# A change to a kernel

A Trainium2 kernel in raw Bass. Each change is traced through the code before it is run; then its result is given, and at the end why.

## The inputs

From the reference program:

~~~python
D_MODEL = 1024
BATCH = 1
SEQ = 128
DEPTH = 2
DEC_BATCH = 1
DEC_SEQ = 256
PAST_LEN = 128
GRID_W = 64
N_MIXERS = 2
N_MLSTM_LAYERS = (DEPTH + 1) // 2
N_ATTN_LAYERS = DEPTH // 2
EPS = 1e-6
M_HEADS = 4
M_DQK = D_MODEL // (2 * M_HEADS)
M_DV = D_MODEL // M_HEADS
M_CHUNK = 128
M_CONV_W = 3
M_QK_DIM = 2 * M_HEADS * M_DQK
M_V_DIM = M_HEADS * M_DV
M_IN_DIM = M_QK_DIM + M_V_DIM + M_V_DIM + 4 * M_HEADS
M_F_BIAS_LO = 3.0
M_F_BIAS_HI = 6.0
A_HEADS = 16
A_KV_HEADS = 4
A_HEAD_DIM = D_MODEL // A_HEADS
A_ROPE_AXIS = A_HEAD_DIM // 2
ROPE_THETA = 10000.0
Q_BLOCK = 128
A_QKV_DIM = (A_HEADS + 2 * A_KV_HEADS) * A_HEAD_DIM
P_HEADS = 8
P_NKEYS = 128
P_NEXPERTS = P_NKEYS * P_NKEYS
P_DKEY = 256
P_TOPK = 16
P_TOKEN_BLOCK = 128
kernel_name = 'hybrid_mlstm_gqa_peer_diffusion_step'
~~~

The reference program's inputs, by name, type and shape:

~~~text
x_prompt: float32 [1, 128, 1024]
x_sample: float32 [1, 256, 1024]
state_mlstm_C: float32 [1, 1, 2, 4, 128, 256]
state_mlstm_n: float32 [1, 1, 2, 4, 128]
state_mlstm_m: float32 [1, 1, 2, 4]
cache_attn_k: float32 [1, 1, 4, 128, 64]
cache_attn_v: float32 [1, 1, 4, 128, 64]
c: float32 [1, 1024]
c_ctx: float32 [1024]
ada_w: float32 [2, 1024, 6144]
ada_b: float32 [2, 6144]
norm_g: float32 [2, 2, 1024]
final_g: float32 [1024]
mlstm_w_in: float32 [1, 1024, 3088]
mlstm_conv_w: float32 [1, 3, 1024]
mlstm_conv_b: float32 [1, 1024]
mlstm_gate_b: float32 [1, 16]
mlstm_head_g: float32 [1, 1024]
mlstm_w_out: float32 [1, 1024, 1024]
attn_w_qkv: float32 [1, 1024, 1536]
attn_q_g: float32 [1, 64]
attn_k_g: float32 [1, 64]
attn_w_out: float32 [1, 1024, 1024]
peer_w_q: float32 [2, 1024, 2048]
peer_subkeys: float32 [2, 8, 2, 128, 128]
peer_u: float32 [2, 16384, 1024]
peer_v: float32 [2, 16384, 1024]
~~~

## The kernel

This version passes the check below. Parts that the changes do not touch are left out, as marked.

~~~python
import concourse.bass as bass
from concourse import mybir
from contextlib import ExitStack
import numpy as np
F32 = mybir.dt.float32
U32 = mybir.dt.uint32
ALU = mybir.AluOpType
ACT = mybir.ActivationFunctionType
AX = mybir.AxisListType
P = 128
D = 1024
KC = D // P
EPS = 1e-6
DEPTH = 2
MH, DQK, DV = 4, 128, 256
KSCALE = DQK ** -0.5
AH, AKV, HD = 16, 4, 64
ASCALE = HD ** -0.5
QKV = (AH + 2 * AKV) * HD
PH, NKEYS, TOPK = 8, 128, 16
NSETS = 2 * PH
EXPERTS = NKEYS * NKEYS
SLOTS = PH * TOPK
GS = 2
GROUPS = SLOTS // GS
QUARTERS = 4
QH = PH // QUARTERS
RING = 7
AHEAD = 8
WC = 256
HALF = KC // 2
WRING = 5
BANKS = 6
NEG = -1.0e30
PAIRS = [(0, 1, 16), (1, 3, 8), (4, 4, 3), (8, 8, 1)]
assert all(j < w for i0, n, w in PAIRS for i in range(i0, i0 + n) for j in range(TOPK) if (i + 1) * (j + 1) <= TOPK)
NPAIRS = sum(n * w for _, n, w in PAIRS)
PAIR_STARTS = np.cumsum([0] + [w for _, n, w in PAIRS for _ in range(n)])[:TOPK]
PACK = 64
SIDE_PLACES = [(0, 1, 3, 4, 5), (1, 3, 5), (1, 3, 5), (0, 1, 3, 4, 5), (1, 3, 5), (1, 3, 5)]
BLOCKS = {"P": [0], "S": [1, 2]}
COND = [0, 1, 1]
# ... lines 43 to 49 left out
NSMALL = _at
def plan():
    def norm(l, w, g):
        for b in BLOCKS[g]:
            yield ("NORM", l, w, b)
            yield ("NT", l, w, b)
    def mlstm(g):
        nb = len(BLOCKS[g])
# ... lines 58 to 65 left out
            order = list(range(nb))[::1 - 2 * d]
            for n, b in enumerate(order):
                yield from ((k, g, d, b) for k in ("MLD", "MLW", "MLA", "MLB", "MLE"))
                if n < nb - 1:
                    yield from ((k, g, d, b) for k in ("MLC", "MLK", "MLU"))
        yield ("MLN", g)
        yield from ((k, g, h) for h in range(2) for k in ("MLO", "MLM"))
        yield ("T2", 0, g)
        yield from (("OUT", 0, g, h) for h in range(2))
    def attention(g):
        nb = len(BLOCKS[g])
        yield from norm(1, 0, g)
        yield from (("AQKV", g, h) for h in range(3))
        yield from (("AN", g, b) for b in range(nb))
        yield from (("AT", g, b) for b in range(nb))
        yield from ((k, g, b, kv) for b in range(nb) for kv in range(AKV) for k in ("AS", "AP", "AV"))
        yield ("T2", 1, g)
        yield from (("OUT", 1, g, h) for h in range(2))
    def choice(l, g, b, quarters, queries):
        for q in quarters:
            if queries:
                yield ("PQ", l, g, q)
            yield from ((k, l, g, b, q) for k in ("PS", "PT", "PC", "PG"))
    def cost(s):
        both = "S" in s
        return {"MLQK": 13, "MLV": 13, "MLO": 13, "OUT": 13, "PQ": 13, "AQKV": 13, "AS": 4, "AP": 5, "AV": 5, "MR": 3, "MC": 1}.get(s[0], 0) / (2 - both) \
            or {"MLD": 4, "MLW": 4, "MLA": 4, "MLB": 4, "MLE": 5, "MLC": 3, "MLK": 2, "MLU": 5, "MLG": 5, "MLH": 4, "MLM": 3, "MLN": 10, "PS": 4, "PC": 5, "PG": 7, "PT": 5, "AN": 15, "CONV": 6, "NT": 4}.get(s[0], 6)
    def spread(l, b, steps):
        steps = list(steps)
        total = sum(cost(s) for s in steps)
        done = spent = 0
        chosen = QUARTERS - sum(s[0] == "PG" and (s[1], BLOCKS[s[2]][s[3]]) == (l, b) for s in steps)
        for s in steps:
            upto = min(int((GROUPS - 4) * spent / total), chosen * GROUPS // QUARTERS - AHEAD * (chosen < QUARTERS))
            if upto > done:
                yield ("GROUPS", l, b, done, upto)
                done = upto
            yield s
            spent += cost(s)
            chosen += s[0] == "PG" and (s[1], BLOCKS[s[2]][s[3]]) == (l, b)
        yield ("GATE", l, b)
        yield ("GROUPS", l, b, done, GROUPS)
        yield ("FIN", l, b)
    def cell(kinds, d):
        return [(k, "P", d, 0) for k in kinds]
    def mod(l, q):
        for j in range(4):
            yield ("MR", l, q, j)
            if j:
                yield ("MC", l, q, j - 1)
        yield ("MC", l, q, 3)
    def among(steps, extra):
        steps, extra = list(steps), list(extra)
        done = 0
        for n, s in enumerate(steps):
            yield s
            upto = (n + 1) * len(extra) // len(steps)
            yield from extra[done:upto]
            done = upto
# ... lines 125 to 154 left out
PLAN = list(plan())
FIRST_SCORES = ("PS", 0, "P", 0, 0)
def in_order(who):
    late = {"P": (), "A": ("NT", "MLQK", "MLV", "MLO", "AQKV", "PQ", "OUT", "T2", "PS", "MLB", "MLE", "AS", "MR"),
            "D": ("NT", "MLQK", "MLV", "MLO", "MLM", "AQKV", "PQ", "OUT", "T2", "PS", "MLB", "MLE", "MLU", "MC", "AS", "AP", "AV")}[who]
    order, i = [], 0
    while i < len(PLAN):
        if PLAN[i][0] in late and PLAN[i + 1][0] == "GROUPS":
# ... lines 163 to 175 left out
    nb = len(BLOCKS[s[1]]) if len(s) > 1 and s[1] in ("P", "S") else 0
# ... lines 177 to 217 left out
    def cols(w, first, n, per):
        return [(w[first + j], per * (j + 1) - 1) for j in range(n)]
# ... lines 220 to 237 left out
EARLY = WRING + 2 * RING * GS
# ... lines 239 to 242 left out
        for src, last in weight_tiles(s, A):
# ... lines 244 to 251 left out
ACT_ENDS = ("INIT", "CONV")
IDLE = {"P": ("INIT", "MLK", "NORM", "CONV", "MLN", "MLM", "PT", "PC", "PG", "AN", "FIN", "YOUT", "CACHE"), "A": ("MC", "MLH", "MLK", "MLM", "PT", "PC", "OUT", "FIN", "AP", "AV"),
        "D": ("INIT", "MR", "MLQK", "MLO", "PQ", "AQKV", "T2", "CACHE", "GATE", "FG")}
def dve_ends(s):
    return s[0] in ("MLV", "MLH", "MLE", "MLN", "MLM", "OUT", "PT", "PC", "PG", "AN", "FIN", "YOUT", "NORM") \
        or (s[0] == "MC" and s[2] in (1, 4) and s[3] == 3)
def needed(i, who):
    s = PLAN[i]
    def after(*kinds):
        return max(j for j in range(i) if PLAN[j][0] in kinds) + 1
# ... lines 262 to 283 left out
    if s[0] == "NT" and who == "P":
        return PLAN.index(("NORM", *s[1:])) + 1
    if s[0] in ("MR", "MC"):
        return after("INIT")
    if s[0] == "MLO" and who == "P":
        return after("NT")
    if s[0] == "OUT":
        return after("T2")
    if s[0] == "PS" and who != "D":
        return after("PQ")
    if s[0] == "AS" and who == "P":
        return after("AT")
    if s[0] == "GATE" and who == "P":
        return PLAN.index(("MC", s[1], 5, 3)) + 1
    if s[0] == "FG" and who == "P":
        return after("INIT")
    return i
DIAGS = [(ring, j) for j in range(GS) for ring in range(RING) if j < GS - 1 or not all(ring in p for p in SIDE_PLACES)]
def has_side(order, ring):
    return ring in SIDE_PLACES[order]
def side_sums(n):
    return sum(has_side(g // GROUPS, g % RING) for g in range(n))
def trunk(nc, A, O):
    ctx = ExitStack()
    with ctx:
        def sb(name, shape, dt=F32):
            return ctx.enter_context(nc.sbuf_tensor(name, shape, dt))
        def sem(name):
            return ctx.enter_context(nc.semaphore(name))
# ... lines 313 to 329 left out
        st = sb("st", [P, 240])
        ARENA = 8220
        arena = sb("arena", [P, ARENA])
        def cst(name):
            a, n = SMALL[name]
            return small[:, a:a + n]
# ... lines 336 to 341 left out
        w_gate = cst("w_gate").rearrange("p (k n) -> p k n", k=KC)
        def area(at, *shape):
            n = 1
            for v in shape:
                n *= v
            assert at + n <= ARENA, (at, shape)
            a = arena[:, at:at + n]
            if len(shape) == 2:
                a = a.rearrange("p (a b) -> p a b", b=shape[1])
            if len(shape) == 3:
                a = a.rearrange("p (a b c) -> p a b c", b=shape[1], c=shape[2])
            return a, at + n
        xn, at = area(0, D)
        raw, _ = area(at, KC, 2 * P + 2)
        hm, _ = area(at, 2, D)
# ... lines 357 to 360 left out
        W = xn[:, 0:512].rearrange("p (h n) -> p h n", n=P)
        WT = xn[:, 512:1024].rearrange("p (h n) -> p h n", n=P)
        Nn = sb("Nn", [P, MH, DV + 1])
        Nflat = Nn[:].rearrange("p a b -> p (a b)")
        gbc = Nflat[:, 0:D]
        final_gain = hT[:].rearrange("p a b -> p (a b)")[:, 0:D]
        def normed(s):
            return xb[:, 1, :] if s[1:3] == (0, 0) and s[3] > 0 else xn
        qkv, at = area(D, 2, QKV)
        qTa, at = area(at, AH // 2, 2 * P)
        kTa, at = area(at, AKV, 3 * P)
        kdup, at = area(at, AKV, 2, HD)
        vc = Nflat[:, 0:AKV * HD].rearrange("p (v n) -> p v n", n=HD)
        sq20 = area(D + 2 * QKV, 20 * HD)[0]
        prA = [hT[:].rearrange("p a b -> p (a b)")[:, i * 3 * P:(i + 1) * 3 * P] for i in range(4)]
        qTp, at = area(D, NSETS, 2 * P)
        sc, at = area(at, NSETS, NKEYS)
        cand, at = area(at, PH // 2, TOPK * TOPK)
        top1 = Nflat[:, 0:256].rearrange("p (s k) -> p s k", k=TOPK)
        i1f = Nflat[:, 256:512].rearrange("p (s k) -> p s k", k=TOPK)
        topc = Nflat[:, 512:640].rearrange("p (s k) -> p s k", k=TOPK)
        pij = Nflat[:, 640:896].rearrange("p (a s) -> p a s", a=2)
        i1u = xn[:, 0:256].bitcast(U32).rearrange("p (s k) -> p s k", k=TOPK)
        posu = xn[:, 256:384].bitcast(U32).rearrange("p (s k) -> p s k", k=TOPK)
        piju = xn[:, 384:640].bitcast(U32).rearrange("p (a s) -> p a s", a=2)
        e12 = xn[:, 640:896].rearrange("p (a s) -> p a s", a=2)
        def cols(a, n):
            return st[:, a:a + n]
        ssq, ms, sd, rstd = (cols(i * 20, 20) for i in range(4))
# ... lines 390 to 399 left out
        def cell(g, d):
            if (g, d) != ("P", 1):
                return (W, WT, Cst, rall, nMp, t12, ae, dww, dw)
            second = [side[:, 8 * i:8 * i + n] for i, n in enumerate((4, 4, 8, 8, 8, 8))]
            return (hm[:, 1, 0:512].rearrange("p (h n) -> p h n", n=P), hm[:, 1, 512:1024].rearrange("p (h n) -> p h n", n=P),
                    va[:, 1], *second)
        def weighed_keys(g, d):
            return diag[:].rearrange("p a b -> p (a b)")[:, 512 * d:512 * d + 512].rearrange("p (h n) -> p h n", n=P) if g == "P" else W
        def shared(g, d):
            return 0 if g == "P" else d
# ... lines 410 to 413 left out
        acc = ctx.enter_context(nc.psum_tensor("acc", [P, D], F32))
        banks = [ctx.enter_context(nc.psum_tensor(f"bank{i}", [P, 512], F32)) for i in range(BANKS)]
# ... lines 416 to 419 left out
        tile_full = sem("tile_full")
        act_freed, dve_freed = sem("act_emptied_tile"), sem("dve_emptied_tile")
        freed = {"A": act_freed, "D": dve_freed}
        act_step, dve_step = sem("act_step"), sem("dve_step")
        act_chain, dve_chain = sem("act_chain"), sem("dve_chain")
        zeroed = sem("zeroed")
        squares, mean_sq, root = sem("squares"), sem("mean_sq"), sem("root")
# ... lines 427 to 435 left out
        sum_read, y_done, stored = sem("sum_read"), sem("y_done"), sem("stored")
        def places(who):
            owner, seen = [], {}
            place = {"first": 0, "chain": 0}
# ... lines 440 to 444 left out
                held += {"MLD": 1, "MLW": len(psum_tiles(s)) - 1, "MLA": shared - 1, "MLC": len(psum_tiles(s)), "MLK": shared - 1}.get(s[0], 0)
# ... lines 446 to 450 left out
            def begin(i):
                place["first"] = before[i][0]
                s = PLAN[i]
                if s[0] in (*IDLE[who], "GROUPS") or (s[0] == "PS" and who == "A" and s[4]) \
                        or (s[0] == "MLU" and who == "A" and s[1] == "S") \
                        or (s[0] in ("MLD", "MLB", "MLE") and who == "A" and s[1] == "P"):
                    return 0, 0, 0, 0, 0
                counts = before[needed(i, who)]
                return (0, counts[1], 0, 0, 0) if s[0] == "PS" and who == "P" else counts
            def of(step):
                return before[PLAN.index(step)][0] - place["first"]
            def tile(j):
                return banks[(place["first"] + j) % BANKS]
            def full(j):
                return place["first"] + j + 1
            def by(j):
                return freed[owner[place["first"] + j][0]]
            def emptied(j):
                return owner[place["first"] + j][1]
            def next_of(sem, k=1):
                key = id(sem)
                seen[key] = seen.get(key, 0) + k
                return seen[key]
            def one():
                place["chain"] += 1
                return 1
            def noted():
                return place["chain"]
            return begin, of, tile, full, by, emptied, next_of, one, noted
        def weight_place(i):
            if i < WRING:
                return wt[:, i, :]
            row, half = divmod(i - WRING, 2)
            return rows[:, row, half * HALF * WC:(half + 1) * HALF * WC]
        def tok(b):
            return slice(b * P, (b + 1) * P)
        GORDER = [(0, 0), (0, 1), (0, 2), (1, 0), (1, 1), (1, 2)]
# ... lines 488 to 491 left out
            def straight(g0, g1):
                for g in range(g0, g1):
                    n = base + g
                    body(order, n, g * GS, n % RING, n // RING, g, False)
# ... lines 496 to 510 left out
        def _(sp):
            sp.dma_start(small[:], A["small"]).then_inc(inputs_in, 16)
            for n, (src, place, turn, free) in enumerate(loads):
                if n == 4:
                    sp.dma_start(x[:, 0, :], A["x_prompt"][0]).then_inc(prompt_in, 16)
                if n == EARLY:
                    sp.dma_start(x[:, 1:3, :], A["x_sample"][0].rearrange("(b p) n -> p b n", p=P)).then_inc(sample_in, 16)
                if free:
                    sp.wait_ge(tile_full, free)
                sp.dma_start(weight_place(place)[:, 0:src.shape[1]], src).then_inc(w_in[place], 16)
# ... lines 521 to 541 left out
            begin, of, tile, full, by, emptied, next_of, one, noted = places("P")
            used = [0]
            def open_tile(j):
                if full(j) > BANKS:
                    pe.wait_ge(by(j - BANKS), emptied(j - BANKS))
                return tile(j)
            def mm(out, lhsT, rhs, start, stop):
                return nc.tensor.matmul(out, lhsT, rhs, start=start, stop=stop)
            def weights():
                halves = loads[used[0]:used[0] + 2]
                used[0] += 2
                seen = [0]
                parts = [weight_place(place).rearrange("p (k n) -> p k n", k=HALF) for _, place, _, _ in halves]
                def part(k, c=slice(0, WC)):
                    if k // HALF >= seen[0]:
                        _, place, turn, _ = halves[seen[0]]
                        seen[0] += 1
                        pe.wait_ge(w_in[place], 16 * turn)
                    return parts[k // HALF][:, k % HALF, c]
                return part
            def product(out, lhs, rhs):
                for k in range(KC):
                    last = mm(out, lhs(k), rhs(k), k == 0, k == KC - 1)
                return last
            def transposes(out, ins):
                for i, a in enumerate(ins):
                    last = nc.tensor.transpose(out[:, i * P:(i + 1) * P], a, ident)
                return last
            def by_token(n_tiles, blocks):
                for j in range(n_tiles):
                    w = weights()
                    for b in range(blocks):
                        t = open_tile(j * blocks + b)
                        product(t[:, 0:WC], lambda k: hT[:, k, tok(b)], lambda k: w(k)).then_inc(tile_full, 1)
            def by_feature(n_tokens):
                for j in range(2):
                    w = weights()
                    for i in range(2):
                        t = open_tile(2 * j + i)
                        product(t[:, 0:n_tokens], lambda k: w(k, slice(i * P, (i + 1) * P)),
                                lambda k: hT[:, k, 0:n_tokens]).then_inc(tile_full, 1)
            def on_all_partitions(j, column):
                for i in range(2):
                    t = open_tile(j + i)
                    for k in range(4):
                        last = mm(t[:, k * P:(k + 1) * P], column(4 * i + k).to_broadcast([P, P]), ident, True, True)
                    last.then_inc(tile_full, 1)
            def add_up(order, n, ring, first):
                pe.wait_ge(diags, n + 1)
                for j in range(GS - has_side(order, ring)):
                    r = ring * GS + j
                    for h in range(2):
                        last = nc.tensor.matmul(acc[:, h * 512:(h + 1) * 512], diag[:, DIAGS.index((ring, j)), :],
                                                rows[:, r, D + h * 512:D + (h + 1) * 512],
                                                start=first and j == 0, stop=True, skip_group_check=True)
                last.then_inc(summed, 1)
            def group(order, n, slot, ring, turn, g, opens):
                if g == 2 and n >= GROUPS:
                    pe.wait_ge(sum_read, n // GROUPS)
                if g is None or g >= 2:
                    add_up(order, n - 2, (ring - 2) % RING, g == 2)
            def last_groups(order, n):
                add_up(order, n - 2, (n - 2) % RING, False)
                add_up(order, n - 1, (n - 1) % RING, False)
# ... lines 606 to 771 left out
        def _(act):
            begin, of, tile, full, by, emptied, next_of, one, noted = places("A")
            sent = {"stored": 0, "state_out": 0}
            def f(out, in_, func, **kw):
                return nc.scalar.activation(out, in_, func, **kw)
            def copy_tile(j, out, n=512, view=None):
                act.wait_ge(tile_full, full(j))
                t = tile(j)[:, 0:n]
                f(out, view(t) if view else t, ACT.Copy).then_inc(act_freed, 1)
            def rsqrt_parts(src, out=xn):
                f(out, src, ACT.Square, accum_out=ssq[:, 0:1]).then_inc(squares, 1)
                act.wait_ge(mean_sq, next_of(mean_sq))
                f(sd[:, 0:1], ms[:, 0:1], ACT.Sqrt).then_inc(root, 1)
            def diagonals(order, n, ring):
                act.wait_ge(weighted, n + 1)
                for j in range(GS - has_side(order, ring)):
                    last = f(diag[:, DIAGS.index((ring, j)), :], ident, ACT.Copy, scale=wv[:, ring, j:j + 1])
                last.then_inc(diags, 1)
            def group(order, n, slot, ring, turn, g, opens):
                if opens and g != 0:
                    diagonals(order, n - 1, (ring - 1) % RING)
                act.wait_ge(dots, n + 1)
                f(act_out[:, ring, :], act_in[:, ring, :], ACT.Gelu).then_inc(gelus, 1)
                if not opens:
                    diagonals(order, n - 1, (ring - 1) % RING)
            def last_groups(order, n):
                diagonals(order, n - 1, (n - 1) % RING)
            def store(out, in_):
                act.dma_start(out, in_).then_inc(stored, 16)
                sent["stored"] += 1
            act.wait_ge(inputs_in, 16)
            for n_entry in in_order("A"):
# ... lines 804 to 883 left out
                elif k in ("MLB", "MLE"):
                    if s[1] == "S":
                        act.wait_ge(act_chain, noted())
                        for i in range(2):
                            h = i + 2 * (k == "MLE")
                            act.wait_ge(tile_full, full(2 * i))
                            t = tile(2 * i)
                            f(Nn[:, h, :], t[:, 0:DV + 1], ACT.Copy, scale=ae[:, h:h + 1]).then_inc(act_freed, 1)
# ... lines 892 to 903 left out
                elif k == "MLN":
                    for b in range(len(BLOCKS[s[1]])):
                        act.wait_ge(mean_sq, next_of(mean_sq))
                        f(sd[:, 0:MH], ms[:, 0:MH], ACT.Sqrt).then_inc(root, 1)
                elif k == "MLO":
                    nb = len(BLOCKS[s[1]])
                    for i in range(2 * nb):
                        act.wait_ge(tile_full, full(i))
                        t = tile(i)
                        out = Nflat[:, i * WC:(i + 1) * WC] if s[1] == "S" else xb[:, 1, (2 * s[2] + i) * WC:(2 * s[2] + i + 1) * WC]
                        f(out, t[:, 0:WC], ACT.Sigmoid).then_inc(act_freed, 1)
                elif k == "T2":
                    _, l, g = s
                    nb = len(BLOCKS[g])
                    for b in range(nb):
                        for i in range(2):
                            act.wait_ge(tile_full, full(2 * b + i))
                            t = tile(2 * b + i)
                            if l == 0:
# ... lines 923 to 939 left out
                elif k == "PG":
                    tc = topc[:, s[4] * QH:(s[4] + 1) * QH, :]
                    act.wait_ge(tops, next_of(tops))
                    for h in range(QH):
                        last = f(tc[:, h, :], tc[:, h, :], ACT.Exp, bias=gsum[:, h:h + 1], accum_out=gsum[:, QH + h:QH + h + 1])
                    last.then_inc(top_exp, 1)
                elif k == "AQKV":
                    _, g, third = s
                    nb = len(BLOCKS[g])
                    for j in range(2):
                        for b in range(nb):
                            c = (2 * third + j) * WC
                            copy_tile(j * nb + b, qkv[:, b, c:c + WC], WC)
                elif k == "AN":
                    _, g, b = s
                    act.wait_ge(mean_sq, next_of(mean_sq))
                    f(sd[:], ms[:], ACT.Sqrt).then_inc(root, 1)
                    if g == "P":
                        act.wait_ge(kv_done, next_of(kv_done))
                        store(O["new_k"][0, 0].rearrange("v t n -> t v n"),
                              qkv[:, 0, AH * HD:(AH + AKV) * HD].rearrange("p (v n) -> p v n", n=HD))
                        store(O["new_v"][0, 0].rearrange("v t n -> t v n"),
                              qkv[:, 0, (AH + AKV) * HD:].rearrange("p (v n) -> p v n", n=HD))
                elif k == "CACHE":
                    act.dma_start(kTa[:, :, 0:P], A["cache_k"].rearrange("p (v n) -> p v n", n=P)).then_inc(cache_in, 16)
                    act.dma_start(vc, A["cache_v"].rearrange("p (v n) -> p v n", n=HD)).then_inc(cache_in, 16)
                elif k == "AT":
                    _, g, b = s
                    for i in range(2):
                        copy_tile(i, qTa[:, 4 * i:4 * i + 4, tok(b)], 512, lambda t: t.rearrange("p (q n) -> p q n", n=P))
                    copy_tile(2, kTa[:, :, tok(b + (g == "S"))], 512, lambda t: t.rearrange("p (v n) -> p v n", n=P))
                elif k == "AS":
                    _, g, b, kv = s
                    n = P if g == "P" else 3 * P
                    for i in range(4):
                        act.wait_ge(row_max, next_of(row_max))
                        act.wait_ge(tile_full, full(i))
                        t = tile(i)
                        f(prA[i][:, 0:n], t[:, 0:n], ACT.Exp, bias=nsmx[:, i:i + 1], scale=ASCALE,
# ... lines 979 to 993 left out
        def _(dve):
            begin, of, tile, full, by, emptied, next_of, one, noted = places("D")
            V = nc.vector
            def bc(ap, n):
                return ap.unsqueeze(len(ap.shape)).to_broadcast([*ap.shape, n])
            def rsqrt(n, width):
                V.tensor_scalar(ms[:, 0:n], ssq[:, 0:n], 1.0 / width, EPS, ALU.mult, ALU.add).then_inc(mean_sq, 1)
                dve.wait_ge(root, next_of(root))
                V.reciprocal(rstd[:, 0:n], sd[:, 0:n]).then_inc(dve_chain, one())
                dve.wait_ge(dve_chain, noted())
            def top16(vals, idx, srcs, meanwhile):
# ... lines 1005 to 1018 left out
                for e in sets:
                    last = V.max_index(idx[:, e, 8:16], vals[:, e, 8:16], srcs[e])
                    if e < len(srcs) - 1:
                        last.then_inc(dve_chain, one())
                last.then_inc(dve_step, 1)
            def weigh(b, n, slot, ring):
                dve.wait_ge(gelus, n + 1)
                g = gate[:, b, slot:slot + GS] if isinstance(slot, int) else gate[:, b, bass.ds(slot, GS)]
                V.tensor_tensor(wv[:, ring, :], act_out[:, ring, :], g, ALU.mult).then_inc(weighted, 1)
            def add_up(n, ring):
                dve.wait_ge(weighted, n + 1)
                V.scalar_tensor_tensor(side[:], rows[:, ring * GS + GS - 1, D:2 * D], wv[:, ring, GS - 1:GS], side[:],
                                       ALU.mult, ALU.add).then_inc(side_summed, 1)
            left = []
            def finish():
                for b, order, n, slot, ring in left:
                    weigh(b, n, slot, ring)
                    if has_side(order, ring):
                        add_up(n, ring)
                left.clear()
            def group(b, place):
                def body(order, n, slot, ring, turn, g, opens):
                    if opens:
                        finish()
# ... lines 1043 to 1045 left out
                    for j in range(GS):
                        r = ring * GS + j
                        dve.wait_ge(rows_in[r], turn * 16 + 16)
                        last = V.tensor_tensor_reduce(out=rows[:, r, 0:D], in0=rows[:, r, 0:D], in1=xb[:, place, :],
                                                      scale=1.0, scalar=0.0, op0=ALU.mult, op1=ALU.add,
# ... lines 1051 to 1059 left out
            for n_entry in in_order("D"):
# ... lines 1061 to 1165 left out
                elif k == "MLD":
                    _, g, d, b = s
                    each = lambda m: m.unsqueeze(1).to_broadcast([P, MH, P])
                    W_, WT_ = cell(g, d)[0:2]
# ... lines 1170 to 1284 left out
                elif k == "OUT":
# ... lines 1286 to 1289 left out
                    for j in range(2):
                        for b in range(nb):
                            i = j * nb + b
                            c = slice((2 * half + j) * WC, (2 * half + j + 1) * WC)
                            dve.wait_ge(tile_full, full(i))
                            t = tile(i)
                            tmp = xn[:, i * WC:(i + 1) * WC]
                            V.tensor_tensor(tmp, t[:, 0:WC], gbc[:, c], ALU.mult).then_inc(dve_freed, 1)
                            dve.wait_ge(by(i), emptied(i))
                            xc = x[:, BLOCKS[g][b], c]
                            last = V.tensor_tensor(xc, xc, tmp, ALU.add)
                            if i < 2 * nb - 1:
                                last.then_inc(dve_chain, one())
                    last.then_inc(dve_step, 1)
                elif k == "PS":
                    n = slice(2 * QH * s[4], 2 * QH * (s[4] + 1))
                    if s == FIRST_SCORES:
                        dve.wait_ge(state_out, 96)
                    dve.wait_ge(tile_full, full(0))
                    V.tensor_copy(sc[:, n, :], tile(0)[:].rearrange("p (e n) -> p e n", n=NKEYS)).then_inc(dve_freed, 1)
                elif k == "PT":
                    q = s[4]
                    n = slice(2 * QH * q, 2 * QH * (q + 1))
                    top16(top1[:, n, :], i1u[:, n, :], [sc[:, e, :] for e in range(n.start, n.stop)], finish)
                elif k == "PC":
# ... lines 1315 to 1318 left out
                    for i0, m, w in PAIRS:
                        c4 = cand[:, 0:QH, at:at + m * w].rearrange("p h (i j) -> p h i j", j=w)
                        V.tensor_tensor(c4, bc(t2[:, :, 0, i0:i0 + m], w),
                                        t2[:, :, 1, 0:w].unsqueeze(2).to_broadcast([P, QH, m, w]), ALU.add).then_inc(dve_chain, one())
                        at += m * w
                    dve.wait_ge(dve_chain, noted())
                    top16(topc[:, n, :], posu[:, n, :], [cand[:, h, 0:NPAIRS] for h in range(QH)], finish)
                elif k == "PG":
# ... lines 1327 to 1337 left out
                    keys = i1f[:, 2 * part * nh:2 * (part + 1) * nh, :]
                    V.tensor_copy(keys, i1u[:, 2 * part * nh:2 * (part + 1) * nh, :]).then_inc(dve_chain, one())
                    dve.wait_ge(dve_chain, noted())
                    keys = keys.rearrange("p (h a) k -> p h a k", a=2)
                    slots = nh * TOPK
                    packed = top1[:, 2 * part * nh:(2 * part + 1) * nh, :]
                    V.scalar_tensor_tensor(packed, keys[:, :, 0, :], float(NKEYS * PACK),
                                           cst("strides").unsqueeze(1).to_broadcast([P, nh, TOPK]), ALU.mult, ALU.add).then_inc(dve_chain, one())
                    place_of = [cand[:, 0:nh, :].rearrange("p a b -> p (a b)"), sc[:, 2 * part * nh:2 * (part + 1) * nh, :].rearrange("p a b -> p (a b)")]
                    V.tensor_tensor(place_of[0].rearrange("p (s e) -> p s e", e=TOPK), bc(pij[:, 0, n], TOPK),
                                    cst("starts").unsqueeze(1).to_broadcast([P, slots, TOPK]), ALU.is_ge).then_inc(dve_chain, one())
                    dve.wait_ge(dve_chain, noted())
                    V.scalar_tensor_tensor(packed[:, :, 1:], keys[:, :, 0, 0:TOPK - 1], float(-NKEYS * PACK), packed[:, :, 1:],
                                           ALU.mult, ALU.add).then_inc(dve_chain, one())
                    dve.wait_ge(dve_chain, noted())
                    hot = [place_of[a].rearrange("p (h s e) -> p h s e", h=nh, e=TOPK) for a in range(2)]
                    V.tensor_tensor(hot[0], hot[0], packed.unsqueeze(2).to_broadcast([P, nh, TOPK, TOPK]), ALU.mult).then_inc(dve_chain, one())
                    dve.wait_ge(dve_chain, noted())
                    V.tensor_reduce(e12[:, 0, n], place_of[0].rearrange("p (s e) -> p s e", e=TOPK), AX.X, ALU.add).then_inc(dve_chain, one())
                    dve.wait_ge(dve_chain, noted())
                    V.tensor_copy(piju[:, 0, n], e12[:, 0, n]).then_inc(dve_chain, one())
# ... lines 1359 to 1363 left out
                    V.tensor_tensor(place_of[1].rearrange("p (s e) -> p s e", e=TOPK), bc(pij[:, 1, n], TOPK),
                                    cst("iota").unsqueeze(1).to_broadcast([P, slots, TOPK]), ALU.is_equal).then_inc(dve_chain, one())
                    V.scalar_tensor_tensor(e12[:, 0, n], e12[:, 0, n], float(l * EXPERTS * PACK), piju[:, 1, n],
                                           ALU.add, ALU.subtract).then_inc(dve_chain, one())
                    dve.wait_ge(dve_chain, noted())
                    V.tensor_tensor(hot[1], hot[1], keys[:, :, 1, :].unsqueeze(2).to_broadcast([P, nh, TOPK, TOPK]), ALU.mult).then_inc(dve_chain, one())
                    dve.wait_ge(dve_chain, noted())
                    V.tensor_reduce(e12[:, 1, n], place_of[1].rearrange("p (s e) -> p s e", e=TOPK), AX.X, ALU.add).then_inc(dve_chain, one())
                    dve.wait_ge(dve_chain, noted())
                    V.scalar_tensor_tensor(eidx[:, blk, n], e12[:, 0, n], 1.0 / PACK, e12[:, 1, n], ALU.mult, ALU.add).then_inc(experts_chosen, 1)
                    dve.wait_ge(top_exp, next_of(top_exp))
                    V.reciprocal(grec[:, 0:nh], gsum[:, nh:2 * nh]).then_inc(dve_chain, one())
                    dve.wait_ge(dve_chain, noted())
                    V.tensor_tensor(gate[:, blk, n].rearrange("p (h k) -> p h k", k=TOPK), tc, bc(grec[:, 0:nh], TOPK), ALU.mult)\
                        .then_inc(dve_step, 1)
                elif k == "AN":
                    _, g, b = s
                    heads = AH + AKV
                    w = qkv[:, b, 0:heads * HD]
                    w3 = w.rearrange("p (h n) -> p h n", n=HD)
                    V.tensor_tensor(sq20, w, w, ALU.mult).then_inc(dve_chain, one())
                    dve.wait_ge(dve_chain, noted())
                    V.tensor_reduce(ssq, sq20.rearrange("p (h n) -> p h n", n=HD), AX.X, ALU.add).then_inc(dve_chain, one())
                    dve.wait_ge(dve_chain, noted())
                    rsqrt(heads, HD)
                    V.tensor_tensor(w3, w3, bc(rstd, HD), ALU.mult).then_inc(dve_chain, one())
                    dve.wait_ge(dve_chain, noted())
                    V.tensor_tensor(w3[:, 0:AH], w3[:, 0:AH], cst("q_g").unsqueeze(1).to_broadcast([P, AH, HD]), ALU.mult).then_inc(dve_chain, one())
                    dve.wait_ge(dve_chain, noted())
                    last = V.tensor_tensor(w3[:, AH:], w3[:, AH:], cst("k_g").unsqueeze(1).to_broadcast([P, AKV, HD]), ALU.mult)
                    if g == "P":
                        last.then_inc(kv_done, 1)
                        dve.wait_ge(kv_done, next_of(kv_done))
                        V.tensor_copy(ssq, rstd).then_inc(dve_step, 1)
                    else:
                        last.then_inc(dve_chain, one())
                        dve.wait_ge(dve_chain, noted())
                        wr = w.rearrange("p (h a r n) -> p h a r n", a=2, r=2, n=16)
                        t = sq20.rearrange("p (r h a n) -> p r h a n", r=2, a=2, n=16)
                        for a in range(2):
                            x1, x2 = wr[:, :, a, 0, :], wr[:, :, a, 1, :]
                            t1, t2 = t[:, 0, :, a, :], t[:, 1, :, a, :]
                            o = b * 32 + a * 16
                            cc = cst("cos")[:, o:o + 16].unsqueeze(1).to_broadcast([P, heads, 16])
                            ss = cst("sin")[:, o:o + 16].unsqueeze(1).to_broadcast([P, heads, 16])
                            V.tensor_tensor(t1, x1, ss, ALU.mult).then_inc(dve_chain, one())
                            V.tensor_tensor(t2, x2, ss, ALU.mult).then_inc(dve_chain, one())
                            dve.wait_ge(dve_chain, noted())
                            V.tensor_tensor(x1, x1, cc, ALU.mult).then_inc(dve_chain, one())
                            V.tensor_tensor(x2, x2, cc, ALU.mult).then_inc(dve_chain, one())
                            dve.wait_ge(dve_chain, noted())
                            V.tensor_tensor(x1, x1, t2, ALU.subtract).then_inc(dve_chain, one())
                            last = V.tensor_tensor(x2, x2, t1, ALU.add)
                            if a == 0:
                                last.then_inc(dve_chain, one())
                                dve.wait_ge(dve_chain, noted())
                        last.then_inc(dve_step, 1)
                elif k == "AT":
                    _, g, b = s
                    keys = qkv[:, b, AH * HD:(AH + AKV) * HD].rearrange("p (v n) -> p v n", n=HD)
                    V.tensor_copy(kdup[:, :, 0, :], keys).then_inc(dve_chain, one())
                    dve.wait_ge(dve_chain, noted())
                    V.tensor_copy(kdup[:, :, 1, :], keys).then_inc(key_pairs, 1)
                elif k == "AS":
                    _, g, b, kv = s
                    n = P if g == "P" else 3 * P
                    for i in range(4):
                        dve.wait_ge(tile_full, full(i))
                        t = tile(i)
                        V.tensor_reduce(smx[:, i:i + 1], t[:, 0:n], AX.X, ALU.max).then_inc(dve_chain, one())
                        dve.wait_ge(dve_chain, noted())
                        V.tensor_scalar(nsmx[:, i:i + 1], smx[:, i:i + 1], -ASCALE, None, ALU.mult).then_inc(row_max, 1)
                elif k == "AP":
                    _, g, b, kv = s
                    n = P if g == "P" else 3 * P
                    for i in range(4):
                        dve.wait_ge(tile_full, full(i))
                        V.tensor_copy(prA[i][:, 0:n], tile(i)[:, 0:n]).then_inc(dve_freed, 1)
                elif k == "AV":
                    _, g, b, kv = s
                    V.reciprocal(rrs, rsum).then_inc(dve_chain, one())
                    dve.wait_ge(dve_chain, noted())
                    dve.wait_ge(tile_full, full(0))
                    t = tile(0)
                    o = qkv[:, b, kv * 4 * HD:(kv * 4 + 4) * HD].rearrange("p (h n) -> p h n", n=HD)
                    V.tensor_tensor(o, t[:, 0:4 * HD].rearrange("p (h n) -> p h n", n=HD), bc(rrs, HD), ALU.mult).then_inc(dve_freed, 1)
                elif k == "FIN":
                    _, l, b = s
                    dve.wait_ge(summed, (GORDER.index((l, b)) + 1) * GROUPS)
                    dve.wait_ge(side_summed, side_sums((GORDER.index((l, b)) + 1) * GROUPS))
                    V.tensor_tensor(xn, acc[:], side[:], ALU.add).then_inc(sum_read, 1)
                    dve.wait_ge(sum_read, next_of(sum_read))
                    V.tensor_tensor(xn, xn, gbc, ALU.mult).then_inc(dve_chain, one())
                    dve.wait_ge(dve_chain, noted())
                    V.tensor_tensor(x[:, b, :], x[:, b, :], xn, ALU.add).then_inc(dve_step, 1)
                elif k == "YOUT":
                    b = s[1]
                    dve.wait_ge(squares, next_of(squares))
                    rsqrt(1, D)
                    V.scalar_tensor_tensor(x[:, b, :], x[:, b, :], rstd[:, 0:1], final_gain, ALU.mult, ALU.mult).then_inc(y_done, 1)
                    dve.wait_ge(y_done, next_of(y_done))
                    V.tensor_copy(ssq[:, 0:1], rstd[:, 0:1]).then_inc(dve_step, 1)
_OUTS = [("y_prompt", (1, 128, 1024)), ("y_sample", (1, 256, 1024)), ("new_C", (1, 1, 2, 4, 128, 256)),
         ("new_n", (1, 1, 2, 4, 128)), ("new_m", (1, 1, 2, 4)), ("new_k", (1, 1, 4, 128, 64)), ("new_v", (1, 1, 4, 128, 64))]
# ... lines 1468 to 1470 left out
    def by_feature(a):
        return np.ascontiguousarray(a).reshape(-1, P).T
    def everywhere(a):
        return np.broadcast_to(np.ascontiguousarray(a).reshape(1, -1), (P, a.size))
# ... lines 1475 to 1496 left out
def tiles_of(w):
    layers, _, n = w.shape
    w = w.reshape(layers, KC, P, n // WC, WC).transpose(0, 3, 2, 1, 4)
    return np.ascontiguousarray(w).reshape(layers * (n // WC), P, KC * WC)
def kernel(**inputs):
# ... lines 1502 to 1506 left out
    arrays["cache_k"] = np.ascontiguousarray(np.tile(v["cache_attn_k"][0, 0].transpose(2, 0, 1).reshape(HD, AKV * P), (2, 1)))
# ... lines 1508 to 1517 left out
    A = {n: nc.dram_tensor(f"in_{n}", a.shape, mybir.dt.from_np(a.dtype), kind="ExternalInput").ap() for n, a in arrays.items()}
    O = {n: nc.dram_tensor(f"out_{n}", shape, F32, kind="ExternalOutput").ap() for n, shape in _OUTS}
# ... lines 1520 to 1523 left out
~~~

## The check

Each version is built for the chip and then run in the instruction-level simulator with its race detector on. The run must end, and the outputs must be finite and agree with the reference within bounds. A version can fail by a data race, a semaphore race, a deadlock, NaN or inf, wrong values, a read of memory that it has not written, or a refusal by the build. The simulator fills memory that was never written with NaN and refuses most reads of bytes that still belong to an earlier tile.

## Change 1, to the kernel above

~~~diff
--- before.py
+++ after.py
@@ -75,8 +75,7 @@
     def attention(g):
         nb = len(BLOCKS[g])
         yield from norm(1, 0, g)
-        yield from (("AQKV", g, h) for h in range(3))
-        yield from (("AN", g, b) for b in range(nb))
+        yield from (("AQKV", g, 0), ("AQKV", g, 1), ("AN", g, 0), ("AQKV", g, 2), ("AN", g, 1), ("AN", g, 2))
         yield from (("AT", g, b) for b in range(nb))
         yield from ((k, g, b, kv) for b in range(nb) for kv in range(AKV) for k in ("AS", "AP", "AV"))
         yield ("T2", 1, g)
@@ -89,7 +88,7 @@
     def cost(s):
         both = "S" in s
         return {"MLQK": 13, "MLV": 13, "MLO": 13, "OUT": 13, "PQ": 13, "AQKV": 13, "AS": 4, "AP": 5, "AV": 5, "MR": 3, "MC": 1}.get(s[0], 0) / (2 - both) \
-            or {"MLD": 4, "MLW": 4, "MLA": 4, "MLB": 4, "MLE": 5, "MLC": 3, "MLK": 2, "MLU": 5, "MLG": 5, "MLH": 4, "MLM": 3, "MLN": 10, "PS": 4, "PC": 5, "PG": 7, "PT": 5, "AN": 15, "CONV": 6, "NT": 4}.get(s[0], 6)
+            or {"MLD": 4, "MLW": 4, "MLA": 4, "MLB": 4, "MLE": 5, "MLC": 3, "MLK": 2, "MLU": 5, "MLG": 5, "MLH": 4, "MLM": 3, "MLN": 10, "PS": 4, "PC": 5, "PG": 7, "PT": 5, "AN": 8, "CONV": 6, "NT": 4}.get(s[0], 6)
     def spread(l, b, steps):
         steps = list(steps)
         total = sum(cost(s) for s in steps)
@@ -293,6 +292,8 @@
         return after("PQ")
     if s[0] == "AS" and who == "P":
         return after("AT")
+    if s[0] == "AN" and who == "D":
+        return PLAN.index(("AQKV", *s[1:])) + 1
     if s[0] == "GATE" and who == "P":
         return PLAN.index(("MC", s[1], 5, 3)) + 1
     if s[0] == "FG" and who == "P":
@@ -371,7 +372,8 @@
         kTa, at = area(at, AKV, 3 * P)
         kdup, at = area(at, AKV, 2, HD)
         vc = Nflat[:, 0:AKV * HD].rearrange("p (v n) -> p v n", n=HD)
-        sq20 = area(D + 2 * QKV, 20 * HD)[0]
+        def squares_of(part, nb):
+            return (xn if part == 2 else area(D + 2 * QKV + part * D, D)[0])[:, 0:nb * (512 if part < 2 else 256)]
         prA = [hT[:].rearrange("p a b -> p (a b)")[:, i * 3 * P:(i + 1) * 3 * P] for i in range(4)]
         qTp, at = area(D, NSETS, 2 * P)
         sc, at = area(at, NSETS, NKEYS)
@@ -949,12 +951,17 @@
                     for j in range(2):
                         for b in range(nb):
                             c = (2 * third + j) * WC
+                            if third < 2 or j == 0:
+                                act.wait_ge(tile_full, full(j * nb + b))
+                                n = 512 if third < 2 else 256
+                                f(squares_of(third, nb)[:, b * n + j * WC:b * n + (j + 1) * WC], tile(j * nb + b)[:, 0:WC], ACT.Square)
                             copy_tile(j * nb + b, qkv[:, b, c:c + WC], WC)
                 elif k == "AN":
-                    _, g, b = s
+                    _, g, part = s
+                    n = len(BLOCKS[g]) * (8 if part < 2 else AKV)
                     act.wait_ge(mean_sq, next_of(mean_sq))
-                    f(sd[:], ms[:], ACT.Sqrt).then_inc(root, 1)
-                    if g == "P":
+                    f(sd[:, 0:n], ms[:, 0:n], ACT.Sqrt).then_inc(root, 1)
+                    if g == "P" and part == 2:
                         act.wait_ge(kv_done, next_of(kv_done))
                         store(O["new_k"][0, 0].rearrange("v t n -> t v n"),
                               qkv[:, 0, AH * HD:(AH + AKV) * HD].rearrange("p (v n) -> p v n", n=HD))
@@ -1377,46 +1384,47 @@
                     V.tensor_tensor(gate[:, blk, n].rearrange("p (h k) -> p h k", k=TOPK), tc, bc(grec[:, 0:nh], TOPK), ALU.mult)\
                         .then_inc(dve_step, 1)
                 elif k == "AN":
-                    _, g, b = s
-                    heads = AH + AKV
-                    w = qkv[:, b, 0:heads * HD]
-                    w3 = w.rearrange("p (h n) -> p h n", n=HD)
-                    V.tensor_tensor(sq20, w, w, ALU.mult).then_inc(dve_chain, one())
-                    dve.wait_ge(dve_chain, noted())
-                    V.tensor_reduce(ssq, sq20.rearrange("p (h n) -> p h n", n=HD), AX.X, ALU.add).then_inc(dve_chain, one())
-                    dve.wait_ge(dve_chain, noted())
-                    rsqrt(heads, HD)
-                    V.tensor_tensor(w3, w3, bc(rstd, HD), ALU.mult).then_inc(dve_chain, one())
-                    dve.wait_ge(dve_chain, noted())
-                    V.tensor_tensor(w3[:, 0:AH], w3[:, 0:AH], cst("q_g").unsqueeze(1).to_broadcast([P, AH, HD]), ALU.mult).then_inc(dve_chain, one())
-                    dve.wait_ge(dve_chain, noted())
-                    last = V.tensor_tensor(w3[:, AH:], w3[:, AH:], cst("k_g").unsqueeze(1).to_broadcast([P, AKV, HD]), ALU.mult)
-                    if g == "P":
+                    _, g, part = s
+                    nb = len(BLOCKS[g])
+                    heads = 8 if part < 2 else AKV
+                    w = qkv[:, 0:nb, part * 512:part * 512 + heads * HD]
+                    w4 = w.rearrange("p b (h n) -> p b h n", n=HD)
+                    sq = squares_of(part, nb)
+                    rows_of = rstd[:, 0:nb * heads].rearrange("p (b h) -> p b h", b=nb)
+                    V.tensor_reduce(ssq[:, 0:nb * heads], sq.rearrange("p (h n) -> p h n", n=HD), AX.X, ALU.add).then_inc(dve_chain, one())
+                    dve.wait_ge(dve_chain, noted())
+                    rsqrt(nb * heads, HD)
+                    V.tensor_tensor(w4, w4, bc(rows_of, HD), ALU.mult).then_inc(dve_chain, one())
+                    dve.wait_ge(dve_chain, noted())
+                    gain_of = cst("q_g" if part < 2 else "k_g")
+                    for b in range(nb):
+                        last = V.tensor_tensor(w4[:, b], w4[:, b], gain_of.unsqueeze(1).to_broadcast([P, heads, HD]), ALU.mult)
+                        if b < nb - 1:
+                            last.then_inc(dve_chain, one())
+                    if g == "P" and part == 2:
                         last.then_inc(kv_done, 1)
                         dve.wait_ge(kv_done, next_of(kv_done))
-                        V.tensor_copy(ssq, rstd).then_inc(dve_step, 1)
+                        V.tensor_copy(ssq[:, 0:1], rstd[:, 0:1]).then_inc(dve_step, 1)
+                    elif g == "P":
+                        last.then_inc(dve_step, 1)
                     else:
                         last.then_inc(dve_chain, one())
                         dve.wait_ge(dve_chain, noted())
-                        wr = w.rearrange("p (h a r n) -> p h a r n", a=2, r=2, n=16)
-                        t = sq20.rearrange("p (r h a n) -> p r h a n", r=2, a=2, n=16)
-                        for a in range(2):
-                            x1, x2 = wr[:, :, a, 0, :], wr[:, :, a, 1, :]
-                            t1, t2 = t[:, 0, :, a, :], t[:, 1, :, a, :]
-                            o = b * 32 + a * 16
-                            cc = cst("cos")[:, o:o + 16].unsqueeze(1).to_broadcast([P, heads, 16])
-                            ss = cst("sin")[:, o:o + 16].unsqueeze(1).to_broadcast([P, heads, 16])
-                            V.tensor_tensor(t1, x1, ss, ALU.mult).then_inc(dve_chain, one())
-                            V.tensor_tensor(t2, x2, ss, ALU.mult).then_inc(dve_chain, one())
+                        for b in range(nb):
+                            wr = w4[:, b].rearrange("p h (a r n) -> p h a r n", a=2, r=2)
+                            t = sq[:, b * heads * HD:(b + 1) * heads * HD].rearrange("p (r h a n) -> p r h a n", r=2, a=2, n=16)
+                            x1, x2, t1, t2 = wr[:, :, :, 0, :], wr[:, :, :, 1, :], t[:, 0], t[:, 1]
+                            turn = lambda name: cst(name)[:, b * 32:b * 32 + 32].rearrange("p (a n) -> p a n", a=2).unsqueeze(1).to_broadcast([P, heads, 2, 16])
+                            V.tensor_tensor(t1, x1, turn("sin"), ALU.mult).then_inc(dve_chain, one())
+                            V.tensor_tensor(t2, x2, turn("sin"), ALU.mult).then_inc(dve_chain, one())
                             dve.wait_ge(dve_chain, noted())
-                            V.tensor_tensor(x1, x1, cc, ALU.mult).then_inc(dve_chain, one())
-                            V.tensor_tensor(x2, x2, cc, ALU.mult).then_inc(dve_chain, one())
+                            V.tensor_tensor(x1, x1, turn("cos"), ALU.mult).then_inc(dve_chain, one())
+                            V.tensor_tensor(x2, x2, turn("cos"), ALU.mult).then_inc(dve_chain, one())
                             dve.wait_ge(dve_chain, noted())
                             V.tensor_tensor(x1, x1, t2, ALU.subtract).then_inc(dve_chain, one())
                             last = V.tensor_tensor(x2, x2, t1, ALU.add)
-                            if a == 0:
+                            if b < nb - 1:
                                 last.then_inc(dve_chain, one())
-                                dve.wait_ge(dve_chain, noted())
                         last.then_inc(dve_step, 1)
                 elif k == "AT":
                     _, g, b = s
~~~

### Trace

1. Hunks, in order.
- `attention`: AQKV 0, AQKV 1, AN 0, AQKV 2, AN 1, AN 2. The third field of AN is now a column part, not a block.
- `cost`: AN goes from 15 to 8, which moves the GROUPS boundaries.
- `needed`: AN on the Vector queue uses the counts just after `("AQKV", g, part)`.
- Buffers: `sq20` goes; `squares_of(part, nb)` gives arena columns from 4096, from 5120, or `xn`.
- ACT AQKV: adds a Square from PSUM into `squares_of`, before `copy_tile`.
- ACT AN: Sqrt over n columns; the `new_k`/`new_v` stores only at part 2.
- DVE AN: reduction of those squares, rsqrt, gains per block, rotation per block; `dve_chain`, `kv_done`, `dve_step`.

2. Plan and step counts. For "P", nb=1, and for "S", nb=2; both get three AN steps. `dve_ends` contains "AN", so each must give exactly one `dve_step`. P parts 0 and 1: `elif g == "P": last.then_inc(dve_step, 1)`. P part 2: the `tensor_copy` into `ssq[:, 0:1]`. S: `last.then_inc(dve_step, 1)` after the `for b` loop, once. That is one each. Old S had two AN steps and now has three, but the counts come from PLAN. Does any left-out line of `needed` or `plan` read AN's third field as a block? Those lines are left out; nothing printed does so.

3. Arena space. D + 2*QKV = 1024 + 3072 = 4096. Part 0 covers [4096, 5120) and part 1 [5120, 6144). `qTa` has 8*256 = 2048 columns, [4096, 6144). `kTa` starts at 6144 and runs to 7680; `kdup` ends at 8192. Does a square reach the keys that the CACHE DMA puts into `kTa[:, :, 0:P]`? With nb=2, part 1 is 2*512 = 1024 columns and ends exactly at 6144, so no. Part 2 is at most 512 columns of `xn`, [0, 512).

4. Layout of the squares. For third 0 or 1, the write is `b * n + j * WC` with n=512: b=0 gives 0 and 256, b=1 gives 512 and 768. For third 2 only j=0 is squared, n=256: 0 and 256. The tile is `tile(j * nb + b)`, the same one that `copy_tile` takes, and it holds qkv columns (2*third + j)*256. Part 0 reads qkv 0:512, part 1 512:1024, part 2 1024:1280, which are the key heads. `sq.rearrange("p (h n) -> p h n", n=HD)` yields nb*heads = 8, 16, 4 or 8 sums, in (b, h) order, matching `rows_of`. `ssq` has 20 columns, so 16 fit. Every square read has been written.

5. Does the Square have an order to the Vector read, as it carries no increment? The copy of the same tile follows it on ACT with `.then_inc(act_freed, 1)`. The Trainium skill's PSUM page makes the ScalarE queue strict FIFO, and its ScalarE page says back-to-back ACTIVATEs overlap by about 93 ns. The Square streams the same 256 columns and enters the pipe first, so its results leave before those of the copy; PG's `last.then_inc(top_exp, 1)` has the same form. How the counts from `before` turn into waits is in left-out lines. The index passed is AQKV of that part plus one, so the part's tile releases lie inside it. The Square also reads the bank before the copy's release, so PE cannot refill it early.

6. Overwrites by the Square. Part 0 and 1 columns were `qTp` [1024, 5120) and `sc` [5120, 7168) in an earlier choice. Can a late PG read of `sc` meet a Square? ACT waits `tile_full` for AQKV; PE's AQKV follows NT, and `if s[0] == "NT" and who == "P"` makes NT wait for NORM, which stands after PG on the Vector queue (PG and NORM are not in its `late` tuple). PE's own reads of `qTp` precede AQKV on PE. That chain closes it, if no choice is interleaved inside attention; `attention` itself yields none, and the callers in `plan` are partly left out.

7. `xn` at AQKV 2. NT transposes read `normed(s)`, which is `xn` in layer 1. PE starts and completes matmuls in program order per the TensorE page, so AQKV 2's `tile_full` follows those reads. Does DVE use `xn` between NORM and AQKV 2? AN 0's squares use 4096 onward, and the qkv columns it rewrites start at 1024, past `xn`. FIN writes `xn`, but `spread` yields it after all its steps. MC's body is left out. OUT writes `xn` later on the same Vector queue as AN 2. No collision appears.

8. AN 0 beside AQKV 1 or 2. DVE rewrites qkv 0:512 in place while ACT fills 1024:1536: disjoint in each 1536-column row. AN 1 writes 512:1024 only, after AQKV 1. AN 2 takes 1024:1280 and needs AQKV 2. ACT's Square reads PSUM, not qkv, so DVE's normalisation cannot spoil it.

9. AN 1 is released without AN 0's `dve_step`. What may still run is the tail of AN 0, touching qkv 0:512 and squares part 0. AN 1 writes `ssq` first; AN 0's reader of it was the `tensor_scalar` that signalled `mean_sq`, followed by the wait on `root`. `ms` was read by the Sqrt that signalled `root`. `sd` was read by a reciprocal closed by a `dve_chain` wait; `rstd` was read by the `w4` multiply, also waited. So the shared statistics are clear.

10. DVE operations inside AN. Reduce, wait, rsqrt, multiply, wait, gains. Gains for b=0 and b=1 write different blocks. S then increments and waits before rotating. P part 2 waits on its own `kv_done` before the copy. Rotation: t1 and t2 products, wait, cosine products, wait, subtract and add. Block 1 starts without a wait, but uses `w4[:, 1]` and the second half of `sq`. Heads 8: 2*8*2*16 = 512; heads 4: 256. Both factor exactly. `turn` takes columns b*32 to b*32+32 as (a, n), equal to old `o = b*32 + a*16`. The old code used `ss` for both t1 and t2, and so does the new one. Operands have at most three free dims, [nb, heads, 64] or [heads, 2, 16], no more than the `hot` products.

11. Handshakes and cycles. Each AN has one `mean_sq` and one `root` on both sides. ACT runs AQKV 0, AQKV 1, Sqrt 0, AQKV 2; PE idles in AN. S needs 4 banks per AQKV with six available: PE's third tile of AQKV 1 waits for ACT's release from AQKV 0, which is ahead. DVE AN 0 waits for ACT AN 0, which needs AQKV 1 tiles and `mean_sq`; AN 0's earlier `needed` lets `mean_sq` come without AQKV 1. No cycle appears. `in_order` is partly left out, but AN is late for nobody.

12. Stores and cost. ACT issues `new_k` and `new_v` after `kv_done`; V columns 1280:1536 were copied by AQKV 2, counted before DVE's part 2. The lower cost only shifts `upto`, still capped by `chosen * GROUPS // QUARTERS - AHEAD * (chosen < QUARTERS)`, so groups cannot pass chosen experts. `run_groups` is left out.

13. Weighing. No fault was found. The riskiest access is the unsignalled Square into `xn` and the old `sc` columns; the `tile_full` wait closes its front, and the `act_freed` increment of the following copy its back. What remains is in left-out lines of `needed` and `plan`. The forecast is a pass.

Verdict before the run: it passes the check (chance of passing: 84 in 100).

### Result

The version passed the check. It also gave the right result on a Trainium2 chip.

## Why change 1 passed

A near version read memory that it had not written, or went out of bounds:

~~~text
RuntimeError: Attempt to read data for sbuf tensor st (id: 23) accessed memory that's partially uninitialized
~~~

From that version to this one:

~~~diff
--- before.py
+++ after.py
@@ -1405,5 +1405,5 @@
                         last.then_inc(kv_done, 1)
                         dve.wait_ge(kv_done, next_of(kv_done))
-                        V.tensor_copy(ssq, rstd).then_inc(dve_step, 1)
+                        V.tensor_copy(ssq[:, 0:1], rstd[:, 0:1]).then_inc(dve_step, 1)
                     elif g == "P":
                         last.then_inc(dve_step, 1)
~~~

The likeliest break is the shared statistics in `st`. The old step worked on 20 heads, so `ssq`, `ms`, `sd` and `rstd` were filled over all 20 columns, and `V.tensor_copy(ssq, rstd)` for the prompt read only written values. After the split, the prompt has nb = 1 and its three parts fill 8, 8 and 4 columns, always from column 0. No prompt AN step fills columns 8 to 19 of `rstd`.

The near version kept the full-width copy. Its message names `st` as "partially uninitialized". It does not name the instruction, but this copy is the only line that differs. The passing line reads `rstd[:, 0:1]`, which `rsqrt(nb * heads, HD)` wrote in the same step. The copy only carries the `dve_step` increment after the `kv_done` wait, so one column is enough.

The other accesses are narrowed alike: `f(sd[:, 0:n], ms[:, 0:n], ACT.Sqrt)` and the reduction into `ssq[:, 0:nb * heads]`. For the squares, part 1 ends at arena column 6144 where `kTa` begins, and the AQKV counts in `needed` release each part. The rule that a read must find written bytes is the checker's, stated in the check and the message.

The trace in hindsight. The forecast was right. Step 13 rests it on the Square's ordering, with steps 3, 4, 9 and 11 closing the layout, the statistics and the handshakes. The column that the near version got wrong was not examined: step 2 mentions the `tensor_copy` into `ssq[:, 0:1]` and step 10 its wait, but neither asks whether its source in `rstd` was written. Step 4 checks that 16 sums fit in 20 columns, not which columns stay empty. Steps 2, 5, 6, 7, 11 and 12 rest partly on left-out lines of `plan`, `needed`, `places`, `in_order` or `run_groups`, or on the unseen MC body. The pass settles those doubts for the simulator; the chip run gave the right result once, which does not prove every order.

To carry over. When one wide step is split into narrower ones that reuse the same statistics columns, check that every remaining read of them, including a small copy that only carries a semaphore increment, is no wider than what has been written.
